# A change to a kernel

A Trainium2 kernel in raw Bass. Each change is traced through the code before it is run; then its result is given, and at the end why.

## The inputs

From the reference program:

~~~python
D_MODEL = 1024
BATCH = 1
SEQ = 256
DEPTH = 2
N_A_LAYERS = DEPTH // 2
N_B_LAYERS = DEPTH - N_A_LAYERS
N_DENSE = (DEPTH + 1) // 2
N_MOE = DEPTH // 2
D_RNN = D_MODEL
RNN_BLOCKS = 8
RNN_BLOCK_W = D_RNN // RNN_BLOCKS
CONV_W = 4
LRU_C = 8.0
HEAD_DIM = 64
N_Q_HEADS = D_MODEL // HEAD_DIM
N_KV_HEADS = 4
GROUP = N_Q_HEADS // N_KV_HEADS
WINDOW = 128
BLOCK = 128
ROPE_THETA = 10000.0
D_FF = 3 * D_MODEL
N_EXPERTS = 8
TOP_K = 2
D_FF_EXPERT = 7 * D_MODEL // 2
EPS = 1e-6
F32 = jnp.float32
kernel_name = "hybrid_rglru_yoco_swa_sink_moe"
~~~

The reference program's inputs, by name, type and shape:

~~~text
x: float32 [1, 256, 1024]
c: float32 [1, 1024]
positions: int32 [1, 256]
ada_w: float32 [2, 1024, 6144]
ada_b: float32 [2, 6144]
mix_norm: float32 [2, 1024]
ffn_norm: float32 [2, 1024]
a_w_in: float32 [1, 1024, 2048]
a_conv_w: float32 [1, 4, 1024]
a_conv_b: float32 [1, 1024]
a_gx_w: float32 [1, 8, 128, 128]
a_gx_b: float32 [1, 1024]
a_ga_w: float32 [1, 8, 128, 128]
a_ga_b: float32 [1, 1024]
a_lambda: float32 [1, 1024]
a_w_out: float32 [1, 1024, 1024]
kv_norm: float32 [1024]
kv_ada_w: float32 [1024, 2048]
kv_ada_b: float32 [2048]
w_kv: float32 [1024, 512]
k_norm: float32 [64]
b_w_q: float32 [1, 1024, 1024]
b_q_norm: float32 [1, 64]
b_sinks: float32 [1, 16]
b_w_o: float32 [1, 1024, 1024]
f_w_gu: float32 [1, 1024, 6144]
f_w_down: float32 [1, 3072, 1024]
m_router: float32 [1, 1024, 8]
m_w_gu: float32 [1, 8, 1024, 7168]
m_w_down: float32 [1, 8, 3584, 1024]
~~~

## The kernel

This version passes the check below. Parts that the changes do not touch are left out, as marked.

~~~python
import math
from contextlib import ExitStack
import concourse.bass as bass
from concourse import mybir
F32 = mybir.dt.float32
I32 = mybir.dt.int32
F32R = mybir.dt.float32r
ALU = mybir.AluOpType
ACT = mybir.ActivationFunctionType
AX = mybir.AxisListType
P = 128
D = 1024
SEQ = 256
KC = D // P
# ... lines 15 to 18 left out
HD = 64
NH = D // HD
NKV = 4
EPS = 1e-6
LRU_C = 8.0
CAP = 128
NBLK = -(-SEQ // CAP)
RING = 7
WB = 4
SLOT = 4096
UC = 512
PAIRS_DENSE = D_FF // (2 * P)
# ... lines 31 to 35 left out
class Signal:
    def __init__(self, sem):
        self.sem, self.n = sem, 0
    def up(self, ins):
        ins.then_inc(self.sem, 1)
        self.n += 1
def build(nc, x, c, positions, inv_freq, ada_w, ada_b, mix_norm, ffn_norm, a_w_in, a_conv_w, a_conv_b,
# ... lines 43 to 45 left out
    with ctx:
        def sb(name, shape, dt=F32):
            return ctx.enter_context(nc.sbuf_tensor(name, shape, dt))
        def sem(name):
            return ctx.enter_context(nc.semaphore(name))
        ring = [sb(f"ring{i}", [P, SLOT]) for i in range(RING)]
        xT = sb("xT", [P, KC, SEQ])
        A = sb("A", [P, KC, SEQ])
        cols = sb("cols", [P, 224])
        mod = sb("mod", [P, 112])
        aff = sb("aff", [P, 40])
        gate1 = sb("gate1", [P, 32])
        cact = sb("cact", [P, 8])
# ... lines 59 to 64 stand in the diff
        before = sb("before", [P, P])
        mask = sb("mask", [P, 3 * P])
        iota = sb("iota", [P, NBLK * CAP])
        rms = sb("rms", [P, SEQ])
        rstd = sb("rstd", [P, SEQ])
# ... lines 70 to 97 left out
        bank = [ctx.enter_context(nc.psum_tensor(f"bank{i}", [P, 512], F32)) for i in range(8)]
        with ExitStack() as region:
            def shared(name, shape, dt=F32):
                return region.enter_context(nc.sbuf_tensor(name, shape, dt))
            H = shared("H", [P, KC, SEQ])
            G = shared("G", [P, KC, SEQ])
            B = shared("B", [P, KC, SEQ])
            C = shared("C", [P, KC, SEQ])
            Dd = shared("Dd", [P, KC, SEQ])
            dup = shared("dup", [P, 1024])
            PT = shared("PT", [P, 2, 512])
            rtmp = shared("rtmp", [P, UC])
            kT = shared("kT", [P, NKV, SEQ])
            vt = shared("vt", [P, NB, NKV * HD])
# ... lines 112 to 123 stand in the diff
            xh = shared("xh", [P, 2, KC, CAP], F32R)
            xl = shared("xl", [P, 2, KC, CAP], F32R)
            hs = shared("hs", [P, UC])
            hh = shared("hh", [P, 4, CAP], F32R)
# ... lines 128 to 130 left out
        ada_acc = lambda v: (sqb if v % 4 < 2 else qw)[:, v % 2, :]
# ... lines 132 to 145 left out
        gates, pos, msk = rt[:, 9, :, 0:E], rt[:, 10, :, 0:E], rt[:, 11, :, 0:E]
        CA_BIAS, CA_MIX = 0, 112
        CB = P
        CB_FFN, CB_KVN, CB_CONVW, CB_CONVB, CB_GXB, CB_GAB, CB_LAM, CB_C = (
# ... lines 150 to 154 left out
        ring_full = [sem(f"ring_full{i}") for i in range(RING)]
        consts = sem("consts")
# ... lines 157 to 162 stand in the diff
        ada_mm = sem("ada_mm")
        ada_done = sem("ada_done")
        cact_ready = sem("cact_ready")
        mod_ready = sem("mod_ready")
        dve_step = sem("dve_step")
        act_step = sem("act_step")
        x_new = sem("x_new")
        sq_done = sem("sq_done")
        stat_mm = sem("stat_mm")
        rms_done = sem("rms_done")
        xn_done = sem("xn_done")
        h_done = sem("h_done")
        conv_done = sem("conv_done")
        lam_a = sem("lam_a")
        lam_d = sem("lam_d")
        lru_a = sem("lru_a")
        lru_var = sem("lru_var")
        lru_beta = sem("lru_beta")
        mix_done = sem("mix_done")
        fx_ready = sem("fx_ready")
        fh_ready = sem("fh_ready")
        fl_ready = sem("fl_ready")
        dhi_ready = sem("dhi_ready")
        dlo_ready = sem("dlo_ready")
        dense_used = sem("dense_used")
# ... lines 188 to 256 left out
        def cols_of(w, c0):
            src = w.rearrange("(k p) n -> p k n", p=P)[:, :, c0:c0 + UC]
            return [(lambda s: s[:, 0:KC * UC].rearrange("p (k n) -> p k n", k=KC), src)]
# ... lines 260 to 269 left out
        def unit(name, parts, used_by):
            name_of[name] = len(units)
            units.append(parts)
# ... lines 273 to 283 stand in the diff
                for t in range(GROUPS):
                    for kind in ("g", "u"):
# ... lines 286 to 300 left out
        dense_steps = list(step_order(PAIRS_DENSE))
# ... lines 302 to 308 left out
        def dense_pair_time(n):
            return next((dense_steps[m][0] for m in range(n + 1, DSTEPS) if dense_steps[m][1] == 0), PAIRS_DENSE)
        def ada_beside(t):
            n = ADA_IN_DENSE
# ... lines 313 to 333 stand in the diff
            if t % 2:
# ... lines 335 to 348 stand in the diff
            s = (u - U0) % RING
            sofar[s] += 16 * len(units[u])
            full_at.append((s, sofar[s]))
# ... lines 352 to 354 left out
        for u in range(U0, len(units)):
            s = (u - U0) % RING
            sofar[s] += 16 * len(units[u])
            full_at.append((s, sofar[s]))
# ... lines 359 to 374 stand in the diff
            reg = eng.alloc_register(f"job_{eng.engine.name}")
            eng.reg_mov(reg, E)
            most = eng.value_load(cnt_i[0:1, E:E + 1], min_val=0, max_val=SEQ)
            with eng.If(most > CAP):
                with eng.Fori(0, E) as e:
                    n = eng.value_load(cnt_i[0:1, bass.ds(e, 1)], min_val=0, max_val=SEQ)
                    for b in range(1, NBLK):
                        with eng.If(n > b * CAP):
                            j = eng.snap(reg, min_val=E, max_val=E * NBLK)
                            job(j, e, b, **how)
                            eng.reg_add(reg, reg, 1)
        def dense_raw(t, part):
            row = part if part < 4 else 2 * (t % 2) + part - 4
            s = full_at[name_of[("gu", t) if part < 4 else ("down", t // 2)]][0]
# ... lines 389 to 394 stand in the diff
                (pa_rows, 112, mix_norm.rearrange("l n -> (l n)")), (pb_rows, 0, ffn_norm.rearrange("l n -> (l n)")),
                (pb_rows, 16, kv_norm), (pb_rows, 24, a_conv_w[0].rearrange("l n -> (l n)")),
# ... lines 397 to 401 left out
        def _(sp):
# ... lines 403 to 406 left out
            for u, parts in enumerate(units):
# ... lines 408 to 410 left out
                for dst, src in parts:
                    sp.dma_start(dst(ring[s]), src).then_inc(ring_full[s], 16)
            sp.wait_ge(y_added, 16 * E)
            def job(j, e, blk=0):
                gu = m_w_gu[0][bass.ds(e, 1)].rearrange("o r n -> (o r) n")
                down = m_w_down[0][bass.ds(e, 1)].rearrange("o r n -> (o r) n")
                for i, (kind, t) in enumerate(job_units):
                    sp.wait_ge(lo_ready, j * STEPS + (4 * (i - RING) + 4))
                    for dst, src in moe_part(gu, down, kind, t):
                        sp.dma_start(dst(ring[i % RING]), src).then_inc(ring_full[i % RING], 16)
# ... lines 421 to 430 left out
        def _(pool):
# ... lines 432 to 448 left out
            do(nc.gpsimd.iota(iota_i[:, :], pattern=[[1, NBLK * CAP]], base=0, channel_multiplier=0))
            do(nc.gpsimd.tensor_copy(iota[:, :], iota_i[:, :]))
# ... lines 451 to 456 stand in the diff
                    nc.gpsimd.tensor_scalar(pick(n, e), iota[:, 0:CAP], rank[:, 0, n, e:e + 1], None,
# ... lines 458 to 466 left out
            def scatter(e):
# ... lines 468 to 472 left out
                nc.gpsimd.indirect_dma_start(
                    out=out[0], out_offset=bass.IndirectOffsetOnAxis(ap=lst_i[:, e:e + 1], axis=0),
                    in_=y[:, :], in_offset=None, compute_op=ALU.add).then_inc(y_added, 16)
# ... lines 476 to 485 left out
        def _(act):
            step = Signal(act_step)
            def then(ins, signal=None):
                s = signal or step
                s.up(ins)
                act.wait_ge(s.sem, s.n)
# ... lines 492 to 496 left out
            act.dma_start(inv_bc[:, :], inv_freq.to_broadcast([P, HD // 2])).then_inc(misc_in, 16)
            act.dma_start(kg[:, :], k_norm[None, :].to_broadcast([P, HD])).then_inc(misc_in, 16)
            act.dma_start(qg[:, :], b_q_norm.to_broadcast([P, HD])).then_inc(misc_in, 16)
            act.dma_start(sinks[:, :], b_sinks.to_broadcast([P, NH])).then_inc(misc_in, 16)
            act.dma_start(rt_w[:, :, :], m_router[0].rearrange("(k p) e -> p k e", p=P)).then_inc(misc_in, 16)
            act.wait_ge(consts, CONSTS)
# ... lines 503 to 514 stand in the diff
                        act.wait_ge(xn_done, 4 * q + k // 2 + 1)
                        then(nc.scalar.activation(dst[:, k, :], A[:, k, :], ACT.Identity, scale=aff[:, a0 + k:a0 + k + 1],
                                                  bias=mod[:, sh0 + k:sh0 + k + 1]), h_sig)
            norm(0, [(H, 0, 0)])
            la = Signal(lam_a)
            then(nc.scalar.activation(lru[:, 0, :], cols[:, CB_LAM:CB_LAM + 8], ACT.Abs), la)
# ... lines 521 to 566 stand in the diff
                    after(act, gl_ready, m)
                    for i in range(2):
                        nc.scalar.activation(silu[:, i, :], bank[i][:, 0:SEQ], ACT.Silu).then_inc(silu_done, 1)
                if (part == 1 and t) or (m == PAIRS_DENSE - 1 and part == 4):
                    act.wait_ge(hid_done, m + 1)
                    nc.scalar.activation(gh[:, m % 2, :, :], silu[:, :, :], ACT.Copy).then_inc(gh_ready, 1)
# ... lines 573 to 576 left out
            then(nc.scalar.activation(cos2[:, :, 0:32], turn[:, :, :], ACT.Sin, scale=-1.0, bias=half_pi[:, 0:1]), ra)
            norm(2, [(H, 16, 48), (C, 24, 64)])
# ... lines 579 to 585 stand in the diff
                if T >= 2:
                    act.wait_ge(ss_done, T - 1)
                then(nc.scalar.activation(sqb[:, T % 2, 0:w], bank[a % 2][:, 0:w], ACT.Square), qs)
            def roots(T):
                nh = 4 if T < 2 else 8
                act.wait_ge(ss_done, T + 1)
                then(nc.scalar.activation(ssq[:, T % 2, 0:nh], ssq[:, T % 2, 0:nh], ACT.Sqrt, scale=1.0 / HD,
                                          bias=eps[:, 0:1]), rq)
# ... lines 594 to 639 left out
            def take(g, b, signal, at):
                act.wait_ge(signal, at)
                for i in range(2):
                    nc.scalar.activation(xh[:, b, 4 * i:4 * i + 4, :],
                                         bank[3 + 3 * i][:, :].rearrange("p (k s) -> p k s", k=4),
                                         ACT.Copy).then_inc(xh_ready, 1)
            def xrow_out(n):
                act.wait_ge(xrow_tp, n + 1)
                row = (y, xg)[n]
                for i in range(2):
                    ins = nc.scalar.activation(row[:, 512 * i:512 * i + 512], bank[3 + 3 * i][:, :], ACT.Copy)
                    ins.then_inc(xrow_done, 1)
# ... lines 652 to 676 left out
            for n, (kind, e, t, part) in enumerate(moe_steps):
                q = GROUPS * e + t
                if part == 0:
                    slot, at = full_at[U0 + n // 4]
                    act.wait_ge(ring_full[slot], at)
                if n >= WB:
                    act.wait_ge(step_used, n - WB + 1)
                nc.scalar.activation(whi[:, n % WB, :], moe_raw(n), ACT.Copy).then_inc(hi_ready, 1)
# ... lines 685 to 700 left out
            def job(j, e, blk=0):
                take(j, 0, xg_mm, j + (2 - E))
                for n, (kind, _, t, part) in enumerate(job_steps):
                    if part == 0:
                        i = n // 4
                        act.wait_ge(ring_full[i % RING],
                                    j * per_job + (sofar[i % RING] - E * per_job + 16 * (i // RING + 1)))
                    act.wait_ge(step_used, j * STEPS + (n - WB + 1))
                    nc.scalar.activation(whi[:, n % WB, :], moe_raw(n), ACT.Copy).then_inc(hi_ready, 1)
# ... lines 710 to 718 left out
                nc.scalar.activation(selT[:, :], bank[7][:, 0:SEQ], ACT.Copy).then_inc(selT_ready, 1)
# ... lines 720 to 722 left out
        def _(dve):
            step = Signal(dve_step)
            v_ = nc.vector
            def then(ins, signal=None):
                s = signal or step
                s.up(ins)
                dve.wait_ge(s.sem, s.n)
            dve.wait_ge(par_tp, 1)
            then(v_.tensor_copy(cols[:, 0:P + NB_ROWS], bank[5][:, 0:P + NB_ROWS]), Signal(cols_ready))
            xs = Signal(x_new)
# ... lines 733 to 737 left out
            def affine(a0, sc0, g0, signal=None):
                then(v_.scalar_tensor_tensor(out=aff[:, a0:a0 + 8], in0=mod[:, sc0:sc0 + 8], scalar=1.0,
                                             in1=cols[:, g0:g0 + 8], op0=ALU.add, op1=ALU.mult), signal)
# ... lines 741 to 748 stand in the diff
                w = ring[slot][:, 0:KC * UC].rearrange("p (k n) -> p k n", k=KC)[:, k, :]
                if k == 0:
                    if v >= 4:
                        dve.wait_ge(ada_mm, v - 3)
                    dve.wait_ge(ring_full[slot], at)
# ... lines 754 to 760 stand in the diff
                                      ALU.add), ad)
                if v == 3:
                    affine(0, 8, CA_MIX, mr)
                elif v == 5:
                    gate(0, 16)
                elif v == 9:
                    affine(8, 32, CB_FFN, mr)
                elif v == 11:
                    gate(1, 40)
                elif v == 15:
                    affine(16, 56, CB_KVN)
                elif v == 19:
                    affine(24, 72, CA_MIX + 8, mr)
                elif v == 21:
                    gate(2, 80)
                elif v == 25:
                    affine(32, 96, CB_FFN + 8, mr)
                elif v == 27:
                    gate(3, 104)
            xn = Signal(xn_done)
            def norm(q):
                dve.wait_ge(rms_done, q + 1)
                then(v_.reciprocal(rstd[:, :], rms[:, :]))
                for i in range(4):
# ... lines 785 to 797 stand in the diff
            then(v_.tensor_scalar(lru[:, 4, :], lru[:, 2, :], -1.0, None, ALU.add))
            then(v_.tensor_scalar(lru[:, 5, :], lru[:, 4, :], 0.0, None, ALU.is_equal))
            then(v_.tensor_tensor(lru[:, 4, :], lru[:, 4, :], lru[:, 5, :], ALU.add))
# ... lines 801 to 818 left out
            for edge, op in ((3.1415925, ALU.min), (-3.1415925, ALU.max)):
                last = v_.tensor_scalar(ang[:, :, :], ang[:, :, :], edge, None, op)
                if op == ALU.min:
# ... lines 822 to 856 stand in the diff
                    between(T - T0)
                    dve.wait_ge(acc_full[T % 2], T // 2 + 1)
                    for a in range(2):
                        k = 2 * (T - T0) + a
                        ins = v_.scalar_tensor_tensor(out=xT[:, k, :], in0=bank[T % 2][:, SEQ * a:SEQ * a + SEQ],
                                                      scalar=gate1[:, 8 * g + k:8 * g + k + 1], in1=xT[:, k, :],
                                                      op0=ALU.mult, op1=ALU.add)
                        if a == 0:
# ... lines 865 to 886 stand in the diff
                        dve.wait_ge(silu_done, 2 * m + i + 1)
                        ins = v_.tensor_tensor(silu[:, i, :], silu[:, i, :], bank[i][:, SEQ:2 * SEQ], ALU.mult)
                    ins.then_inc(hid_done, 1)
                if (part == 1 and t) or (m == PAIRS_DENSE - 1 and part == 4):
                    dve.wait_ge(gh_ready, m + 1)
                    v_.tensor_tensor(gl[:, m % 2, :, :], silu[:, :, :], gh[:, m % 2, :, :].bitcast(F32),
                                     ALU.subtract).then_inc(gl_ready, 1)
# ... lines 894 to 901 left out
            dve.wait_ge(dense_used, DSTEPS)
# ... lines 903 to 910 left out
            then(v_.tensor_scalar(sin2[:, :, 0:32], sin2[:, :, 32:64], -1.0, None, ALU.mult))
# ... lines 912 to 918 stand in the diff
                q_ = qw[:, T % 2, 0:w].rearrange("p (h d) -> p h d", d=HD)
                dve.wait_ge(qsq_done, T + 1)
                if k_task:
# ... lines 922 to 925 left out
                ins = v_.tensor_tensor(q_, ps, gain, ALU.mult)
                ins.then_inc(acc_free[a % 2], 1)
                dve.wait_ge(acc_free[a % 2], ACC_FREE_AT[a])
# ... lines 929 to 967 left out
            for h in range(NH):
                if h + 2 < NH:
# ... lines 970 to 976 stand in the diff
            R = lambda i: rt[:, i, :, 0:E]
# ... lines 978 to 1007 left out
            def select(g, e, blk):
                after(dve, xg_mm, g)
                for n in range(NB):
                    ins = v_.tensor_scalar(sel[:, n, :], iota[:, blk * CAP:(blk + 1) * CAP],
                                           rt[:, 10, n, bass.ds(e, 1)], rt[:, 11, n, bass.ds(e, 1)],
                                           ALU.is_equal, ALU.mult)
                ins.then_inc(sel_ready, 1)
            def rest(g, b):
                for i in range(2):
                    dve.wait_ge(xh_ready, g * 2 + (i + 1))
                    v_.tensor_tensor(xl[:, b, 4 * i:4 * i + 4, :],
                                     bank[3 + 3 * i][:, :].rearrange("p (k s) -> p k s", k=4),
                                     xh[:, b, 4 * i:4 * i + 4, :].bitcast(F32), ALU.subtract).then_inc(xl_ready, 1)
            def hidden_lo(q, hi=hh, lo=hl):
                dve.wait_ge(hh_ready, q + 1)
                v_.tensor_tensor(lo[:, :, :], bank[2][:, :].rearrange("p (i s) -> p i s", i=4),
                                 hi[:, :, :].bitcast(F32), ALU.subtract).then_inc(hl_ready, 1)
            def product(q, at):
                dve.wait_ge(step_used, at)
# ... lines 1027 to 1063 left out
            def job(j, e, blk=0):
                select(j + (1 - E), e, blk)
                for b in range(NB):
                    ins = v_.tensor_scalar(selg[:, b, :], iota[:, blk * CAP:(blk + 1) * CAP],
                                           rt[:, 10, b, bass.ds(e, 1)], rt[:, 9, b, bass.ds(e, 1)],
                                           ALU.is_equal, ALU.mult)
                ins.then_inc(selg_ready, 1)
                rest(j, 0)
                for n, (kind, _, t, part) in enumerate(job_steps):
                    dve.wait_ge(hi_ready, j * STEPS + (n + 1))
                    v_.tensor_tensor(wlo[:, n % WB, :], moe_raw(n), whi[:, n % WB, :].bitcast(F32),
                                     ALU.subtract).then_inc(lo_ready, 1)
# ... lines 1076 to 1083 left out
                for n in range(NB):
                    dve.wait_ge(orow_in, j * 32 + (16 * (n + 1) - 32 * E))
                    for i in range(2):
                        dve.wait_ge(back_mm, j * 4 + (2 * n + i + 1 - 4 * E))
                        half = slice(512 * i, 512 * i + 512)
                        then_x(v_.tensor_tensor(sg, bank[(2, 3, 6, 7)[2 * n + i]][:, :], g2row[:, half], ALU.mult),
                               j * 4 + (2 * n + i + 1 - 4 * E))
                        v_.tensor_tensor(orow[:, half], orow[:, half], sg, ALU.add).then_inc(orow_done, 1)
                        dve.wait_ge(orow_done, j * 4 + (2 * n + i + 1 - 4 * E))
                dve.wait_ge(orow_out, j * 32 + (32 - 32 * E))
            def then_x(ins, at):
                ins.then_inc(orow_mul, 1)
                dve.wait_ge(orow_mul, at)
            more_jobs(dve, job)
        @block.tensor
        def _(pe):
            mm = nc.tensor.matmul
# ... lines 1101 to 1113 left out
            def arrived(name):
                s, at = full_at[name_of[name]]
                pe.wait_ge(ring_full[s], at)
                return ring[s]
            def columns(name):
                return arrived(name)[:, 0:KC * UC].rearrange("p (k n) -> p k n", k=KC)
            tasks = [0]
            def acc_bank():
                T = tasks[0]
                tasks[0] += 1
# ... lines 1124 to 1150 stand in the diff
                for tk in range(2):
                    T, b = acc_bank()
                    for a in range(2):
                        i = 2 * tk + a
                        for k in range(KC):
                            if ready is not None and tk == 0 and a == 0:
                                pe.wait_ge(ready, r0 + k + 1)
                            last = mm(b[:, SEQ * a:SEQ * a + SEQ], w[:, k, i * P:(i + 1) * P], src[:, k, :],
# ... lines 1159 to 1186 stand in the diff
                mm(o, hi, xs[1], start=False, stop=False, skip_group_check=True)
                return mm(o, lo, xs[0], start=False, stop=stop, skip_group_check=True)
            for n, (t, part) in enumerate(dense_steps):
# ... lines 1190 to 1193 left out
                pe.wait_ge(dlo_ready, n + 1)
                if part < 4:
                    for a in range(2):
                        k = 2 * part + a
                        if t == 0:
                            pe.wait_ge(fl_ready, k + 1)
                        for c in range(4):
                            half, i = c // 2, c % 2
# ... lines 1202 to 1209 left out
                last.then_inc(dense_used, 1)
# ... lines 1211 to 1217 left out
            for n in range(NB):
                T, b = acc_bank()
                for k in range(KC):
                    if n == 0:
                        pe.wait_ge(h_done, 8 + k + 1)
                    last = mm(b[:, :], H[:, k, n * P:(n + 1) * P], w_kv_[:, k, :], start=k == 0, stop=k == KC - 1)
                last.then_inc(acc_full[T % 2], 1)
            def to_T(T):
# ... lines 1226 to 1228 left out
                for i in range(4):
                    src = (kdup[:, T, :, :, :].rearrange("p h t d -> p (h t d)") if T < 2 else qw[:, T % 2, :])
# ... lines 1231 to 1233 left out
            pe.wait_ge(h_done, 24)
            for hf in range(2):
                wq = columns(("q", hf))
                for n in range(NB):
# ... lines 1238 to 1240 left out
                    last.then_inc(acc_full[T % 2], 1)
# ... lines 1242 to 1244 left out
            def scores(h):
                lo, k, g = HD * (h % 2), h // 2, h // (NH // NKV)
# ... lines 1247 to 1447 left out
~~~

## The check

Each version is built for the chip and then run in the instruction-level simulator with its race detector on. The run must end, and the outputs must be finite and agree with the reference within bounds. A version can fail by a data race, a semaphore race, a deadlock, NaN or inf, wrong values, a read of memory that it has not written, or a refusal by the build. The simulator fills memory that was never written with NaN and refuses most reads of bytes that still belong to an earlier tile.

## Change 1, to the kernel above

~~~diff
--- before.py
+++ after.py
@@ -59,6 +59,7 @@
         lru = sb("lru", [P, 8, 8])
         s8 = lru[:, 7, :]
         eps = sb("eps", [P, 1])
+        idle = sb("idle", [P, 1])
         ident = sb("ident", [P, P])
         ones = sb("ones", [P, P])
         mean_w = sb("mean_w", [P, P])
@@ -112,12 +113,12 @@
             sqb = shared("sqb", [P, 2, UC])
             qw = shared("qw", [P, 2, UC])
         with ExitStack() as region:
+            dhi = shared("dhi", [P, WB, 1024], F32R)
             fh = shared("fh", [P, KC, SEQ], F32R)
-            dhi = shared("dhi", [P, WB, 1024], F32R)
+            fl = shared("fl", [P, KC, SEQ], F32R)
             dlo = shared("dlo", [P, WB, 1024], F32R)
             gh = shared("gh", [P, 2, 2, SEQ], F32R)
             gl = shared("gl", [P, 2, 2, SEQ], F32R)
-            fl = shared("fl", [P, KC, SEQ], F32R)
         with ExitStack() as region:
             whi = shared("whi", [P, WB, 1024], F32R)
             wlo = shared("wlo", [P, WB, 1024], F32R)
@@ -157,6 +158,14 @@
         par_tp = sem("par_tp")
         cols_ready = sem("cols_ready")
         x_tp = sem("x_tp")
+        xb_full = sem("xb_full")
+        gate_full = sem("gate_full")
+        gate_free = sem("gate_free")
+        yb_full = sem("yb_full")
+        yb_free = sem("yb_free")
+        out_full = sem("out_full")
+        pool_step = sem("pool_step")
+        pool_sum = sem("pool_sum")
         acc_full = [sem(f"acc_full{b}") for b in range(2)]
         acc_free = [sem(f"acc_free{b}") for b in range(2)]
         ada_sum = sem("ada_sum")
@@ -273,11 +282,19 @@
             last_use.append(used_by)
         def task_end(T):
             return acc_full[T % 2], ACC_FULL_AT[T]
-        ACC_FULL_AT = {T: T // 2 + 1 for T in range(30)}
+        ACC_FULL_AT = {T: T // 2 + 1 for T in range(10)}
         ADA_IN_DENSE = 15
-        ADA_ON_PE = 1
+        ADA_ON_PE = (0, 1)
+        ADA_ON_POOL = (5, 7, 9)
+        ADA3_ON_DVE = KC // 2
+        def pool_sum_at(v):
+            return sum(u <= v for u in ADA_ON_POOL)
         def ada_sum_at(v):
-            return v + 1 if v < ADA_ON_PE else v
+            return v + 1 - sum(u <= v for u in ADA_ON_PE + ADA_ON_POOL)
+        def ada_used(v):
+            if v in ADA_ON_PE or v == 3:
+                return ada_mm, v + 1
+            return (pool_sum, pool_sum_at(v)) if v in ADA_ON_POOL else (ada_sum, ada_sum_at(v))
         def moe_order(experts):
             prev = None
             for e in range(experts):
@@ -313,21 +330,24 @@
             return range(10 + n * t // PAIRS_DENSE, 10 + n * (t + 1) // PAIRS_DENSE)
         def ada_unit(v):
             w, v0 = (ada_w[0], 0) if v < 12 else (kv_ada_w, 12) if v < 16 else (ada_w[1], 16)
-            unit(("ada", v), cols_of(w, (v - v0) * UC), (ada_mm, v + 1) if v == ADA_ON_PE else (ada_sum, ada_sum_at(v)))
+            unit(("ada", v), cols_of(w, (v - v0) * UC), ada_used(v))
         for v in range(4):
             ada_unit(v)
-        for i in range(3):
-            unit(("in", i), cols_of(a_w_in[0], i * UC), task_end(2 * i + 1))
+        for i in range(2):
+            unit(("in", i), cols_of(a_w_in[0], i * UC), (xb_full, 2 * i + 2))
+        ada_unit(4)
         unit("gates", [
             (lambda s: s[:, 0:1024].rearrange("p (k n) -> p k n", k=8), a_ga_w[0].rearrange("b c d -> c b d")),
             (lambda s: s[:, 1024:2048].rearrange("p (k n) -> p k n", k=8), a_gx_w[0].rearrange("b c d -> c b d"))],
-            task_end(13))
-        for v in range(4, 6):
+            (gate_full, KC))
+        ada_unit(5)
+        for i in range(2):
+            unit(("in", 2 + i), cols_of(a_w_in[0], (2 + i) * UC), (yb_full, 2 * i + 2))
+        for v in (6, 7):
             ada_unit(v)
-        unit(("in", 3), cols_of(a_w_in[0], 3 * UC), task_end(15))
         for i in range(2):
-            unit(("out", i), cols_of(a_w_out[0], i * UC), task_end(17 + 2 * i))
-        for v in range(6, 10):
+            unit(("out", i), cols_of(a_w_out[0], i * UC), (out_full, 4 * i + 4))
+        for v in (8, 9):
             ada_unit(v)
         for t in range(PAIRS_DENSE):
             unit(("gu", t), gate_up_of(f_w_gu[0], D_FF, t), (dlo_ready, dense_steps.index((t, 3)) + 1))
@@ -335,14 +355,14 @@
                 unit(("down", t // 2), down_of(f_w_down[0], t // 2), (dlo_ready, dense_steps.index((t, 5)) + 1))
             for v in ada_beside(t):
                 ada_unit(v)
-        unit("kv", cols_of(w_kv, 0), task_end(21))
+        unit("kv", cols_of(w_kv, 0), task_end(1))
         ada_unit(25)
         for i in range(2):
-            unit(("q", i), cols_of(b_w_q[0], i * UC), task_end(23 + 2 * i))
+            unit(("q", i), cols_of(b_w_q[0], i * UC), task_end(3 + 2 * i))
         for v in (26, 27):
             ada_unit(v)
         for i in range(2):
-            unit(("o", i), cols_of(b_w_o[0], i * UC), task_end(27 + 2 * i))
+            unit(("o", i), cols_of(b_w_o[0], i * UC), task_end(7 + 2 * i))
         U0 = len(units)
         full_at, sofar = [], [0] * RING
         for u in range(U0):
@@ -359,16 +379,14 @@
         job_units = [job_steps[n][:3:2] for n in range(0, STEPS, 4)]
         assert len(job_units) == UNITS and UNITS % RING == 0 and len(moe_steps) == E * STEPS
         per_job = 16 * UNITS // RING
-        acc_tasks = 30
-        ACC_FREE_AT = {T: T // 2 + 1 for T in range(16)} | {T: 9 + (T - 20) // 2 for T in range(20, 26)}
+        acc_tasks = 10
+        ACC_FREE_AT = {T: T // 2 + 1 for T in range(6)}
         def after(eng, sem, v):
             if not isinstance(v, int) or v > 0:
                 eng.wait_ge(sem, v)
         def wait_free(eng, T):
-            if 16 <= T < 20:
-                eng.wait_ge(x_new, 4 + T - 16 + 1)
-            elif T >= 26:
-                eng.wait_ge(x_new, 12 + T - 26 + 1)
+            if T >= 6:
+                eng.wait_ge(x_new, 12 + T - 6 + 1)
             else:
                 eng.wait_ge(acc_free[T % 2], ACC_FREE_AT[T])
         def more_jobs(eng, job, **how):
@@ -389,6 +407,11 @@
             return ring[s][:, 1024 * row:1024 * (row + 1)]
         def moe_raw(n):
             return ring[(n // 4) % RING][:, 1024 * (n % 4):1024 * (n % 4 + 1)]
+        xb_bank = lambda T: bank[T % 2]
+        yb_bank = lambda T: bank[(6, 7, 0, 1)[T]]
+        gate_bank = lambda k: bank[(4, 5)[k % 2]]
+        out_half = lambda a: bank[4 + a // 2][:, SEQ * (a % 2):SEQ * (a % 2) + SEQ]
+        stat_bank = lambda q: bank[0 if q == 1 else 4]
         CONSTS = 14
         rows = [(pb_rows, 88, c[0]),
                 (pa_rows, 0, ada_b[0]), (pa_rows, 48, kv_ada_b), (pa_rows, 64, ada_b[1]),
@@ -451,6 +474,23 @@
             do(nc.gpsimd.iota(tok_i[:, :, :], pattern=[[P, NB], [0, E]], base=0, channel_multiplier=1))
             do(nc.gpsimd.tensor_copy(tg[:, :, :, 0], tok_i[:, :, :]))
             assert made.n == CONSTS
+            step = Signal(pool_step)
+            def then(ins):
+                step.up(ins)
+                pool.wait_ge(pool_step, step.n)
+            pool.wait_ge(cact_ready, 1)
+            for v in ADA_ON_POOL:
+                slot, at = full_at[name_of[("ada", v)]]
+                w = ring[slot][:, 0:KC * UC].rearrange("p (k n) -> p k n", k=KC)
+                pool.wait_ge(ada_mm, v - 3)
+                pool.wait_ge(ring_full[slot], at)
+                then(nc.gpsimd.tensor_scalar(ada_acc(v), w[:, 0, :], cact[:, 0:1], None, ALU.mult))
+                for k in range(1, KC):
+                    then(nc.gpsimd.tensor_scalar(rtmp[:, :], w[:, k, :], cact[:, k:k + 1], None, ALU.mult))
+                    ins = nc.gpsimd.tensor_tensor(ada_acc(v), ada_acc(v), rtmp[:, :], ALU.add)
+                    if k < KC - 1:
+                        then(ins)
+                ins.then_inc(pool_sum, 1)
             pool.wait_ge(rank_ready, 1)
             for e in range(E):
                 for n in range(NB):
@@ -503,12 +543,15 @@
             act.wait_ge(cols_ready, 1)
             then(nc.scalar.activation(cact[:, :], cols[:, CB_C:CB_C + 8], ACT.Silu), Signal(cact_ready))
             h_sig, sqs, rmss = Signal(h_done), Signal(sq_done), Signal(rms_done)
+            def table(func):
+                then(nc.scalar.activation(idle[:, :], eps[:, :], func))
             def norm(q, affines):
+                table(ACT.Sqrt)
                 for i in range(4):
                     act.wait_ge(x_new, 4 * q + i + 1)
                     then(nc.scalar.activation(B[:, 2 * i:2 * i + 2, :], xT[:, 2 * i:2 * i + 2, :], ACT.Square), sqs)
                 act.wait_ge(stat_mm, q + 1)
-                then(nc.scalar.activation(rms[:, :], bank[4][:, 0:SEQ], ACT.Sqrt, bias=eps[:, 0:1]), rmss)
+                then(nc.scalar.activation(rms[:, :], stat_bank(q)[:, 0:SEQ], ACT.Sqrt, bias=eps[:, 0:1]), rmss)
                 act.wait_ge(mod_ready, q + 1)
                 for dst, a0, sh0 in affines:
                     for k in range(KC):
@@ -521,46 +564,46 @@
             then(nc.scalar.activation(lru[:, 1, :], lru[:, 0, :], ACT.Exp, scale=-1.0), la)
             act.wait_ge(lam_d, 1)
             then(nc.scalar.activation(lru[:, 3, :], lru[:, 2, :], ACT.Ln), la)
-            def gelu(T, i):
-                act.wait_ge(acc_full[T % 2], T // 2 + 1)
-                ins = nc.scalar.activation(B[:, 2 * i:2 * i + 2, :], bank[T % 2][:, :].rearrange("p (a n) -> p a n", a=2),
-                                           ACT.Gelu_apprx_tanh)
-                ins.then_inc(acc_free[T % 2], 1)
-                act.wait_ge(acc_free[T % 2], T // 2 + 1)
-            gelu(4, 0)
-            gelu(5, 1)
+            table(ACT.Sigmoid)
+            act.wait_ge(lam_d, 2)
+            gf, ls, bt, yf = Signal(gate_free), Signal(lru_a), Signal(lru_beta), Signal(yb_free)
             for k in range(KC):
-                T = 6 + k
-                act.wait_ge(acc_full[T % 2], T // 2 + 1)
-                then(nc.scalar.activation(A[:, k, :], bank[T % 2][:, 0:SEQ], ACT.Sigmoid,
+                act.wait_ge(gate_full, k + 1)
+                then(nc.scalar.activation(A[:, k, :], gate_bank(k)[:, 0:SEQ], ACT.Sigmoid,
                                           bias=cols[:, CB_GAB + k:CB_GAB + k + 1]))
-                ins = nc.scalar.activation(G[:, k, :], bank[T % 2][:, SEQ:2 * SEQ], ACT.Sigmoid,
-                                           bias=cols[:, CB_GXB + k:CB_GXB + k + 1])
-                ins.then_inc(acc_free[T % 2], 1)
-                act.wait_ge(acc_free[T % 2], T // 2 + 1)
-            act.wait_ge(lam_d, 2)
-            ls = Signal(lru_a)
-            for k in range(KC):
+                then(nc.scalar.activation(G[:, k, :], gate_bank(k)[:, SEQ:2 * SEQ], ACT.Sigmoid,
+                                          bias=cols[:, CB_GXB + k:CB_GXB + k + 1]), gf)
                 then(nc.scalar.activation(Dd[:, k, :], A[:, k, :], ACT.Tanh, scale=s8[:, k:k + 1]))
             for k in range(KC):
                 then(nc.scalar.activation(A[:, k, :], A[:, k, :], ACT.Exp, scale=s8[:, k:k + 1]), ls)
-            gelu(14, 2)
-            gelu(15, 3)
-            bt = Signal(lru_beta)
+            table(ACT.Sqrt)
             for k in range(KC):
                 act.wait_ge(lru_var, k + 1)
                 then(nc.scalar.activation(Dd[:, k, :], Dd[:, k, :], ACT.Sqrt, scale=-1.0), bt)
+            table(ACT.Gelu_apprx_tanh)
+            for i in range(4):
+                act.wait_ge(yb_full, i + 1)
+                then(nc.scalar.activation(B[:, 2 * i:2 * i + 2, :], yb_bank(i)[:, :].rearrange("p (a n) -> p a n", a=2),
+                                          ACT.Gelu_apprx_tanh), yf)
+            def dense_hi(n):
+                t, part = dense_steps[n]
+                if part == 0 or (part == 4 and t % 2 == 0):
+                    slot, at = full_at[name_of[("gu", t) if part == 0 else ("down", t // 2)]]
+                    act.wait_ge(ring_full[slot], at)
+                if n >= WB:
+                    act.wait_ge(dense_used, n - WB + 1)
+                else:
+                    act.wait_ge(mix_done, KC)
+                nc.scalar.activation(dhi[:, n % WB, :], dense_raw(t, part), ACT.Copy).then_inc(dhi_ready, 1)
+            for n in range(WB):
+                dense_hi(n)
             norm(1, [])
             for k in range(KC):
                 act.wait_ge(fx_ready, k + 1)
                 nc.scalar.activation(fh[:, k, :], A[:, k, :], ACT.Copy).then_inc(fh_ready, 1)
             for n, (t, part) in enumerate(dense_steps):
-                if part == 0 or (part == 4 and t % 2 == 0):
-                    slot, at = full_at[name_of[("gu", t) if part == 0 else ("down", t // 2)]]
-                    act.wait_ge(ring_full[slot], at)
                 if n >= WB:
-                    act.wait_ge(dense_used, n - WB + 1)
-                nc.scalar.activation(dhi[:, n % WB, :], dense_raw(t, part), ACT.Copy).then_inc(dhi_ready, 1)
+                    dense_hi(n)
                 m = t - 1 if part < 4 else t
                 if (part == 0 and t) or (m == PAIRS_DENSE - 1 and part == 4):
                     act.wait_ge(dense_used, dense_steps.index((m, 3)) + 1)
@@ -579,7 +622,7 @@
             qs, rq, qk = Signal(qsq_done), Signal(rq_done), Signal(qkT_done)
             def squares(T):
                 w = 256 if T < 2 else UC
-                a = 20 + T
+                a = T
                 act.wait_ge(acc_full[a % 2], a // 2 + 1)
                 if T == 1:
                     act.wait_ge(ada_mm, 26)
@@ -741,8 +784,8 @@
             def gate(i, g0):
                 then(v_.tensor_scalar(gate1[:, 8 * i:8 * i + 8], mod[:, g0:g0 + 8], 1.0, None, ALU.add))
             asum = Signal(ada_sum)
-            def ada_chunks(v):
-                for k in range(KC):
+            def ada_chunks(v, lo=0, hi=KC):
+                for k in range(lo, hi):
                     ada_chunk(v, k)
             def ada_chunk(v, k):
                 slot, at = full_at[name_of[("ada", v)]]
@@ -754,7 +797,7 @@
                     then(v_.tensor_scalar(ada_acc(v), w, cact[:, 0:1], None, ALU.mult))
                 else:
                     then(v_.scalar_tensor_tensor(out=ada_acc(v), in0=w, scalar=cact[:, k:k + 1], in1=ada_acc(v),
-                                                 op0=ALU.mult, op1=ALU.add), asum if k == KC - 1 else None)
+                                                 op0=ALU.mult, op1=ALU.add), asum if k == (ADA3_ON_DVE if v == 3 else KC) - 1 else None)
             def ada(v):
                 dve.wait_ge(ada_mm, v + 1)
                 then(v_.tensor_tensor(mod[:, 4 * v:4 * v + 4], bank[2 + v % 2][:, 0:4], cols[:, 4 * v:4 * v + 4],
@@ -785,13 +828,14 @@
                     then(v_.tensor_tensor(A[:, 2 * i:2 * i + 2, :], xT[:, 2 * i:2 * i + 2, :],
                                           rstd[:, None, :].to_broadcast([P, 2, SEQ]), ALU.mult), xn)
             dve.wait_ge(cact_ready, 1)
-            ada_chunks(0)
             norm(0)
+            ada(0)
             ada_chunks(2)
-            ada(0)
-            ada_chunks(3)
-            for v in range(1, 4):
+            ada(1)
+            ada_chunks(3, 0, ADA3_ON_DVE)
+            for v in range(2, 4):
                 ada(v)
+            ada_chunks(4)
             ld = Signal(lam_d)
             dve.wait_ge(lam_a, 2)
             then(v_.tensor_scalar(lru[:, 2, :], lru[:, 1, :], 1.0, None, ALU.add), ld)
@@ -822,35 +866,39 @@
                     then(last)
             then(last, Signal(rope_d))
             cv = Signal(conv_done)
-            for k in range(KC):
-                T, half = k // 2, bank[(k // 2) % 2][:, SEQ * (k % 2):SEQ * (k % 2) + SEQ]
-                if k % 2 == 0:
-                    dve.wait_ge(acc_full[T % 2], T // 2 + 1)
+            var, mxd = Signal(lru_var), Signal(mix_done)
+            def conv(k):
+                T, half = k // 2, xb_bank(k // 2)[:, SEQ * (k % 2):SEQ * (k % 2) + SEQ]
+                dve.wait_ge(xb_full, T + 1)
                 w = [cols[:, CB_CONVW + 8 * t + k:CB_CONVW + 8 * t + k + 1] for t in range(4)]
                 then(v_.tensor_scalar(C[:, k, :], half, w[3], cols[:, CB_CONVB + k:CB_CONVB + k + 1], ALU.mult, ALU.add))
                 for lag in (1, 2, 3):
-                    ins = v_.scalar_tensor_tensor(out=C[:, k, lag:], in0=half[:, 0:SEQ - lag], scalar=w[3 - lag],
-                                                  in1=C[:, k, lag:], op0=ALU.mult, op1=ALU.add)
-                    if lag < 3:
-                        then(ins)
-                    elif k % 2 == 0:
-                        then(ins, cv)
-                    else:
-                        ins.then_inc(acc_free[T % 2], 1)
-                        dve.wait_ge(acc_free[T % 2], T // 2 + 1)
-                        if T < 2:
-                            ada_chunks(4 + T)
-            var, mxd = Signal(lru_var), Signal(mix_done)
+                    then(v_.scalar_tensor_tensor(out=C[:, k, lag:], in0=half[:, 0:SEQ - lag], scalar=w[3 - lag],
+                                                 in1=C[:, k, lag:], op0=ALU.mult, op1=ALU.add), cv if lag == 3 else None)
+            def gated(k):
+                dve.wait_ge(gate_free, k + 1)
+                then(v_.tensor_tensor(G[:, k, :], G[:, k, :], C[:, k, :], ALU.mult))
+            for k in range(4):
+                conv(k)
+            ada(4)
+            for k in range(4, 8):
+                conv(k)
+                if k % 2:
+                    ada_chunks(6, 0, 3) if k == 5 else ada_chunks(6, 3)
+            for k in range(KC):
+                gated(k)
+            for v in (5, 6):
+                ada(v)
             for k in range(KC):
                 dve.wait_ge(lru_a, k + 1)
                 then(v_.tensor_tensor(lt[:, k % 2, :], A[:, k, :], A[:, k, :], ALU.mult))
                 then(v_.scalar_tensor_tensor(out=Dd[:, k, :], in0=lt[:, k % 2, :], scalar=1.0, in1=Dd[:, k, :],
                                              op0=ALU.add, op1=ALU.mult), var)
             for k in range(KC):
-                then(v_.tensor_tensor(G[:, k, :], G[:, k, :], C[:, k, :], ALU.mult))
                 dve.wait_ge(lru_beta, k + 1)
                 then(v_.tensor_tensor(G[:, k, :], G[:, k, :], Dd[:, k, :], ALU.mult))
                 then(v_.tensor_tensor_scan(C[:, k, :], A[:, k, :], G[:, k, :], 0.0, ALU.mult, ALU.add))
+                dve.wait_ge(yb_free, k // 2 + 1)
                 then(v_.tensor_tensor(C[:, k, :], C[:, k, :], B[:, k, :], ALU.mult), mxd)
             def residual(T0, g, between=lambda i: None):
                 for T in range(T0, T0 + 4):
@@ -865,22 +913,38 @@
                             then(ins)
                         else:
                             then(ins, xs)
-            for v in range(4, 6):
+            def dense_lo(n):
+                dve.wait_ge(dhi_ready, n + 1)
+                v_.tensor_tensor(dlo[:, n % WB, :], dense_raw(*dense_steps[n]), dhi[:, n % WB, :].bitcast(F32),
+                                 ALU.subtract).then_inc(dlo_ready, 1)
+            ada(7)
+            ada_chunks(8)
+            for n in range(WB):
+                dense_lo(n)
+            for v in (8, 9):
                 ada(v)
-            residual(16, 0, lambda i: ada_chunks(6 + i))
-            for v in range(6, 10):
-                ada(v)
-            norm(1)
             for k in range(KC):
-                v_.tensor_scalar(A[:, k, :], A[:, k, :], aff[:, 8 + k:9 + k], mod[:, 24 + k:25 + k],
-                                 ALU.mult, ALU.add).then_inc(fx_ready, 1)
-            for k in range(KC):
-                dve.wait_ge(fh_ready, k + 1)
-                v_.tensor_tensor(fl[:, k, :], A[:, k, :], fh[:, k, :].bitcast(F32), ALU.subtract).then_inc(fl_ready, 1)
+                dve.wait_ge(out_full, k + 1)
+                then(v_.scalar_tensor_tensor(out=xT[:, k, :], in0=out_half(k), scalar=gate1[:, k:k + 1],
+                                             in1=xT[:, k, :], op0=ALU.mult, op1=ALU.add), xs if k % 2 else None)
+            dve.wait_ge(rms_done, 2)
+            then(v_.reciprocal(rstd[:, :], rms[:, :]))
+            def normed(i):
+                then(v_.tensor_tensor(A[:, 2 * i:2 * i + 2, :], xT[:, 2 * i:2 * i + 2, :],
+                                      rstd[:, None, :].to_broadcast([P, 2, SEQ]), ALU.mult))
+            normed(0)
+            for i in range(4):
+                for k in (2 * i, 2 * i + 1):
+                    v_.tensor_scalar(A[:, k, :], A[:, k, :], aff[:, 8 + k:9 + k], mod[:, 24 + k:25 + k],
+                                     ALU.mult, ALU.add).then_inc(fx_ready, 1)
+                if i < 3:
+                    normed(i + 1)
+                for k in (2 * i, 2 * i + 1):
+                    dve.wait_ge(fh_ready, k + 1)
+                    v_.tensor_tensor(fl[:, k, :], A[:, k, :], fh[:, k, :].bitcast(F32), ALU.subtract).then_inc(fl_ready, 1)
             for n, (t, part) in enumerate(dense_steps):
-                dve.wait_ge(dhi_ready, n + 1)
-                v_.tensor_tensor(dlo[:, n % WB, :], dense_raw(t, part), dhi[:, n % WB, :].bitcast(F32),
-                                 ALU.subtract).then_inc(dlo_ready, 1)
+                if n >= WB:
+                    dense_lo(n)
                 m = t - 1 if part < 4 else t
                 if (part == 0 and t) or (m == PAIRS_DENSE - 1 and part == 4):
                     for i in range(2):
@@ -912,7 +976,7 @@
             norm(2)
             ss, rp = Signal(ss_done), Signal(rope_done)
             def qk(T):
-                k_task, n, a = T < 2, T % 2, 20 + T
+                k_task, n, a = T < 2, T % 2, T
                 nh = 4 if k_task else 8
                 w = nh * HD
                 ps = bank[a % 2][:, 0:w].rearrange("p (h d) -> p h d", d=HD)
@@ -970,7 +1034,7 @@
                     scores(h + 2)
                 probs(h)
             dve.wait_ge(qk_tp, 6)
-            residual(26, 2, lambda i: ada_chunks(26 + i) if i < 2 else None)
+            residual(6, 2, lambda i: ada_chunks(26 + i) if i < 2 else None)
             norm(3)
             for v in (26, 27):
                 ada(v)
@@ -1124,27 +1188,35 @@
                 if T >= 2:
                     wait_free(pe, T - 2)
                 return T, bank[T % 2]
-            def stats(q):
-                for k in range(KC):
-                    if k % 2 == 0:
-                        pe.wait_ge(sq_done, 4 * q + k // 2 + 1)
-                    last = mm(bank[4][:, 0:SEQ], mean_w[:, :], B[:, k, :], start=k == 0, stop=k == KC - 1)
-                last.then_inc(stat_mm, 1)
+            def stats(q, pairs=range(4)):
+                for i in pairs:
+                    pe.wait_ge(sq_done, 4 * q + i + 1)
+                    for k in (2 * i, 2 * i + 1):
+                        last = mm(stat_bank(q)[:, 0:SEQ], mean_w[:, :], B[:, k, :], start=k == 0, stop=k == KC - 1)
+                if k == KC - 1:
+                    last.then_inc(stat_mm, 1)
+            def ada_direct(v, k0, stop):
+                w = columns(("ada", v))
+                for i in range(UC // P):
+                    for k in range(k0, KC):
+                        last = mm(bank[2 + v % 2][:, i:i + 1], w[:, k, i * P:(i + 1) * P], cact[:, k:k + 1],
+                                  start=k == k0 and i == 0, stop=stop and k == KC - 1, skip_group_check=True)
+                return last
             def ada(v):
                 if v >= 2:
                     pe.wait_ge(ada_done, v - 1)
-                if v == ADA_ON_PE:
-                    w = columns(("ada", v))
-                    for i in range(UC // P):
-                        for k in range(KC):
-                            last = mm(bank[2 + v % 2][:, i:i + 1], w[:, k, i * P:(i + 1) * P], cact[:, k:k + 1],
-                                      start=k == 0, stop=k == KC - 1)
-                    last.then_inc(ada_mm, 1)
+                if v in ADA_ON_PE:
+                    ada_direct(v, 0, True).then_inc(ada_mm, 1)
                     return
-                pe.wait_ge(ada_sum, ada_sum_at(v))
+                if v == 3:
+                    ada_direct(v, ADA3_ON_DVE, False)
+                if v in ADA_ON_POOL:
+                    pe.wait_ge(pool_sum, pool_sum_at(v))
+                else:
+                    pe.wait_ge(ada_sum, ada_sum_at(v))
                 for i in range(UC // P):
                     last = mm(bank[2 + v % 2][:, i:i + 1], ada_acc(v)[:, i * P:(i + 1) * P], ones[:, 0:1],
-                              start=True, stop=True)
+                              start=v != 3, stop=True, skip_group_check=v == 3)
                 last.then_inc(ada_mm, 1)
             def project(name, src, ready=None, r0=0):
                 w = columns(name)
@@ -1159,28 +1231,74 @@
                                       start=k == 0, stop=k == KC - 1)
                     last.then_inc(acc_full[T % 2], 1)
             stats(0)
+            pe.wait_ge(cact_ready, 1)
             for v in range(4):
                 ada(v)
-            for i in range(3):
-                project(("in", i), H, h_done if i == 0 else None)
-            w = arrived("gates")
-            for k in range(KC):
-                T, b = acc_bank()
-                if k % 2 == 0:
-                    pe.wait_ge(conv_done, k // 2 + 1)
-                else:
-                    wait_free(pe, k // 2)
-                mm(b[:, 0:SEQ], w[:, k * P:(k + 1) * P], C[:, k, :], start=True, stop=True)
-                mm(b[:, SEQ:2 * SEQ], w[:, 1024 + k * P:1024 + (k + 1) * P], C[:, k, :], start=True,
-                   stop=True).then_inc(acc_full[T % 2], 1)
-            project(("in", 3), H)
-            for v in range(4, 6):
+            def pairs(name, tk, b, src, first=False):
+                w = columns(name)
+                for a in range(2):
+                    i = 2 * tk + a
+                    for k in range(KC):
+                        if first and a == 0:
+                            pe.wait_ge(h_done, k + 1)
+                        last = mm(b[:, SEQ * a:SEQ * a + SEQ], w[:, k, i * P:(i + 1) * P], src[:, k, :],
+                                  start=k == 0, stop=k == KC - 1)
+                return last
+            def mix_in(T):
+                if T >= 2:
+                    pe.wait_ge(conv_done, 2 * (T - 1))
+                pairs(("in", T // 2), T % 2, xb_bank(T), H, T == 0).then_inc(xb_full, 1)
+            def side_in(T):
+                if T >= 2:
+                    pe.wait_ge(conv_done, KC)
+                pairs(("in", 2 + T // 2), T % 2, yb_bank(T), H).then_inc(yb_full, 1)
+            def gates(k):
+                w = arrived("gates")
+                pe.wait_ge(conv_done, k + 1)
+                if k >= 2:
+                    pe.wait_ge(gate_free, k - 1)
+                mm(gate_bank(k)[:, 0:SEQ], w[:, k * P:(k + 1) * P], C[:, k, :], start=True, stop=True)
+                mm(gate_bank(k)[:, SEQ:2 * SEQ], w[:, 1024 + k * P:1024 + (k + 1) * P], C[:, k, :], start=True,
+                   stop=True).then_inc(gate_full, 1)
+            def mix_out(a, k):
+                w = columns(("out", a // 4))
+                i = a % 4
+                return mm(out_half(a), w[:, k, i * P:(i + 1) * P], C[:, k, :], start=k == 0 and a % 2 == 0,
+                          stop=k == KC - 1, skip_group_check=True)
+            mix_in(0)
+            mix_in(1)
+            ada(4)
+            mix_in(2)
+            for k in range(2):
+                gates(k)
+            mix_in(3)
+            for k in range(2, 4):
+                gates(k)
+            side_in(0)
+            for k in range(4, 6):
+                gates(k)
+            side_in(1)
+            for k in range(6, KC):
+                gates(k)
+            for v in (5, 6):
                 ada(v)
-            for i in range(2):
-                project(("out", i), C, mix_done if i == 0 else None)
-                for v in (6 + 2 * i, 7 + 2 * i):
-                    ada(v)
-            stats(1)
+            side_in(2)
+            side_in(3)
+            ada(7)
+            pe.wait_ge(yb_free, 2)
+            for k in range(KC - 2):
+                pe.wait_ge(mix_done, k + 1)
+                for a in range(KC):
+                    mix_out(a, k)
+            for v in (8, 9):
+                ada(v)
+            pe.wait_ge(mix_done, KC)
+            for a in range(KC):
+                mix_out(a, KC - 2)
+                mix_out(a, KC - 1).then_inc(out_full, 1)
+                if a % 2 and a > 2:
+                    stats(1, [a // 2 - 1])
+            stats(1, [3])
             def stationary_split(o, w, xs, start, stop):
                 hi, lo = dhi[:, w[0], w[1]:w[1] + P], dlo[:, w[0], w[1]:w[1] + P]
                 mm(o, hi, xs[0], start=start, stop=False, skip_group_check=True)
~~~

### Trace

1. Hunks in order.
 - `idle` [P,1] is added.
 - The dense region is reordered: `dhi`, `fh`, `fl`, `dlo`, `gh`, `gl`.
 - Eight semaphores are added: `xb_full`, `gate_full`, `gate_free`, `yb_full`, `yb_free`, `out_full`, `pool_step`, `pool_sum`.
 - Ada chunks are split among PE (0, 1, half of 3), Pool (5, 7, 9) and DVE. The ring units are reordered, and acc tasks shrink from 30 to 10.
 - Bank maps are new: xb on 0/1, yb on 6/7/0/1, gates on 4/5, out on 4 to 7, statistic 1 on bank 0.
 - Pool gains an ada loop using `rtmp`.
 - ACT gains `table` and an early `dense_hi`; gelu moves late.
 - DVE is reordered, with an early `dense_lo` and a per-column output residual.
 - PE is interleaved, with k-outer `mix_out`.

2. Overlay bytes. H is 0–8192, G to 16384, B to 24576, C to 32768, Dd to 40960, `dup` to 45056, PT to 49152, `rtmp` to 51200, kT to 55296, vt to 57344, then `sqb` and `qw`. The new dense region puts `dhi` on H and G, `fh` on B, `fl` on C, `dlo` on Dd, `dup` and PT, `gh` on `rtmp` and half of kT, and `gl` on the rest up to 57344. `sqb` and `qw` stay clear.

3. Is the early `dhi` write safe? `dense_hi` for n < 4 does `act.wait_ge(mix_done, KC)`. DVE's last mix step waits `yb_free` 4, which needs `yb_full` 4, so PE is done with H. DVE's scan has finished G. B is still live for the squares, but `fh` is written only after `fx_ready`, behind `rms_done` 2 and `stat_mm` 2. `fl` over C comes after DVE has waited `out_full` 8. `dlo` over Dd follows `dhi_ready`, hence `mix_done` 8. The overlays hold.

4. Ada counters. `ada_sum_at` gives v=2→1, 3→2, 4→3, 6→4, 8→5, 10→6, which matches DVE's increment order 2, 3, 4, 6, 8. Pool gives 5→1, 7→2, 9→3. Accumulators: v=5 is `sqb[1]`, 7 is `qw[1]`, 9 is `sqb[1]`. Pool waits `ada_mm` 2, 4 and 6; `qw[1]` was last read by ada(3), the fourth `ada_mm`, and `sqb[1]` by ada(5), the sixth. `rtmp` is rewritten for the next v after a completed later Pool instruction, and each core works on its own partitions throughout. `gh` over `rtmp` follows PE's ada(9), which waits `pool_sum` 3.

5. Ada 3 on PE. `ada_direct(3, 4, False)` starts once, at i=0, k=4; columns 1 to 3 find cleared bits and overwrite. The ones-matmuls then add with `start=v != 3`, which is False. DVE sums k=0..3 and signals at k=3. The value is whole.

6. Ring order for a deadlock: 0–3 ada0–3, 4/5 in0/in1, 6 ada4, 7 gates, 8 ada5, 9/10 in2/in3, 11/12 ada6/ada7, 13/14 out0/out1, 15/16 ada8/ada9, 17 gu0. Unit 7 needs `ada_mm` 1, 9 needs `ada_sum` 1, 10 needs `ada_mm` 4, 11 `xb_full` 2, 12 `xb_full` 4, 14 `gate_full` 8, 15 `pool_sum` 1, 16 `yb_full` 2, 17 `yb_full` 4. PE's ada(3) needs `ada_done` 2; DVE runs ada(0) and ada(1) before it sums half of 3. DVE's ada(4) sits after conv(3), which needs only `xb_full` 2, and PE's ada(4) follows `mix_in(1)`. PE's ada(7) needs `ada_done` 6, and DVE does 5 and 6 before the variances. ACT's `dense_hi(0)` needs gu0, and `yb_full` 4 comes before `mix_done` 8. No cycle appears.

7. Input banks. `mix_in(2)` waits `conv_done` 2 and `mix_in(3)` waits 4, so bank 0 or 1 has been fully read. `conv` waits `xb_full` T+1, raised only after both halves. `gates(k)` waits `gate_free` k-1, so bank 4 or 5 is read before reuse. `side_in(2)` waits `conv_done` 8. All of these hand over whole banks.

8. Output accumulation. For k=0, a=0 starts bank 4 and a=1 goes without start onto cleared bits. For k=0..5 all eight halves are accumulated, after `yb_free` 2; `mix_done` 1 comes after every `gated`, hence `gate_free` 8. The sums are right.

9. Output hand-over. PE then runs, for each a, `mix_out(a, KC - 2)` and `mix_out(a, KC - 1).then_inc(out_full, 1)`. DVE runs `dve.wait_ge(out_full, k + 1)` and reads `out_half(k)`. With `out_half(a)` = `bank[4 + a // 2]`, a=0 and a=1 share bank 4.
 First trip: after a=0, `out_full` is 1. DVE may read bank 4, columns 0–255, on all 128 partitions. PE goes straight on to a=1 and writes bank 4, columns 256–511, on all 128 partitions.
 Does any wait separate them? PE's next DVE-dependent wait is in `stats(1, [a // 2 - 1])`, reached only when `a % 2 and a > 2`, so after a=3. DVE waits only for count 1. Nothing orders the pair.

10. Can DVE really be there in time? Before this it runs `ada(8)` and `ada(9)`; the latter waits `ada_mm` 10, raised by PE just before the final loop. DVE's add and any gate are short, and `mix_done` 8 was already raised by DVE. PE needs four matmuls of 256 columns to finish a=0 and a=1, so DVE is normally waiting at `out_full` 1 when it rises. The pattern repeats: k=2 against a=3 in bank 5, k=4 against a=5 in bank 6, k=6 against a=7 in bank 7. Bytes are disjoint, but the Trainium skill's PSUM page says a TensorE write and a VectorE read in one bank and quadrant collide even at disjoint columns, and that the hardware does not arbitrate.

11. Remaining places. Bank 0 for `stats(1)` follows the gelu read of it, through `mix_done` 8. The pair calls 0, 1, 2, 3 cover all eight chunks, and `stat_mm` rises only at k=7. Tasks 0–9 restart consistently: counts T//2+1, and x_new 13 onward for T ≥ 6. `table` reads `eps` after `CONSTS`.

12. Values, ring order and overlays close. The finding is step 9: reader and writer in one PSUM bank with no edge, likely overlapping on the first trip. The remaining uncertainty is whether the check objects to disjoint columns; it names bank conflicts among its data races. The forecast is a PSUM bank conflict between DVE's read of `out_half(0)` and PE's matmul into `out_half(1)`.

Verdict before the run: it fails with a data race (chance of passing: 30 in 100).

### Result

The version failed with a data race.

~~~text
PsumBankConflict: PSUM bank conflict (core 0): DVE READ(bank4) and the earlier PE WRITE(bank4) both use PSUM bank 4, partitions 0-31, and nothing orders them: the earlier instruction is PE instruction #334 and engine DVE is only synchronized with PE instructions through #332.
Prior Instruction I-8343 :  PE Matmult wait:S[ring_full4]>=32 out=[dt.float32@bank4_set+256:[[512, 128], [1, 256]]] in=[dt.float32@C_set+1792:[[2048, 128], [1, 256]], dt.float32@ring4_set+3712:[[4096, 128], [1, 128]]] start_tensor_calc=False stop_tensor_calc=True tile_size=(128, 128) tile_position=(0, 0)  update:S[out_full]++1
Current Instruction I-4487 : DVE TensorScalarPtr wait:S[out_full]>=1 out=[dt.float32@xT_set:[[2048, 128], [1, 256]]] in=[dt.float32@bank4_set:[[512, 128], [1, 256]], dt.float32@gate1_set:[[32, 128], [1, 1]], dt.float32@xT_set:[[2048, 128], [1, 256]]] op0=AluOpType.mult reverse0=False op1=AluOpType.add reverse1=False apply_transpose=False is_tensor_scalar_addr=False is_scalar_tensor_tensor=True is_tensor_tensor_scan=False negate_second_output=False  update:S[dve_step]++1
~~~

## Trying a fix

Step 9 found this fault: the DVE read of `bank4` waits `out_full` at 1, while the reported PE write at `bank4_set+256` is the a=1 matmul, which raises the count to 2. A repair must make each read wait for both halves of its bank.

~~~diff
--- before.py
+++ after.py
@@ -925,5 +925,5 @@
                 ada(v)
             for k in range(KC):
-                dve.wait_ge(out_full, k + 1)
+                dve.wait_ge(out_full, 2 * (k // 2) + 2)
                 then(v_.scalar_tensor_tensor(out=xT[:, k, :], in0=out_half(k), scalar=gate1[:, k:k + 1],
                                              in1=xT[:, k, :], op0=ALU.mult, op1=ALU.add), xs if k % 2 else None)
~~~

The waits become 2, 2, 4, 4, 6, 6, 8, 8, so PE has left each bank before DVE reads it. PE enters `stats(1, [0])` only after a=3, and its squares need `out_full` 2, so no cycle forms; the later pairs need 4, 6 and 8. Statistic 1 uses bank 0, and the other new bank hand-overs already cover both halves. The remaining risk is a later fault in lines that the first run never reached. Chance of passing: 83 in 100.

The patched version deadlocked.

~~~text
DeadlockException: Deadlock detected!
simulate(): machine quiescent with 56 timeline(s) still parked — deadlock:
  core 0 I-10315: parked on DeviceAcquire { device: Engine { engine: PE, component: WAIT_STAGE }, role: OTHER, parts: DeviceParts { mask: 65535, mode: 0 } }
  core 0 I-10315: parked on SemWait { wait: SyncWait { sync_type: semaphore, id: 138, ant_name: Some("h_done"), wait_mode: sem_ge_imm, wait_value: Some(9), wait_reg: None }, receive_overhead_ns: 29 }
  core 0 I-10317: parked on DeviceAcquire { device: Engine { engine: PE, component: WAIT_STAGE }, role: OTHER, parts: DeviceParts { mask: 65535, mode: 0 } }
  core 0 I-10319: parked on DeviceAcquire { device: Engine { engine: PE, component: WAIT_STAGE }, role: OTHER, parts: DeviceParts { mask: 65535, mode: 0 } }
[cut]
~~~

### A second try, on top of the first

The bank conflict is gone, and a second fault that it hid now shows. PE is parked on `h_done` 9, the first wait of the key/value matmuls, `8 + k + 1` at k=0. ACT raises it in `norm(2, ...)` only after `xn_done` reaches `4 * q + k // 2 + 1`, which is 9. DVE's `norm` raises `xn_done` four times a call. The change replaced DVE's `norm(1)` by `normed(i)`, whose `then` carries no signal, so it counts on `dve_step`. After DVE's `norm(2)` the count is therefore 8, and ACT never passes 9. A repair must supply the four missing increments. Adding `xn` in `normed` keeps every later index `4 * q` true; altering ACT's waits would need a special case for q=2 and q=3.

~~~diff
--- before.py
+++ after.py
@@ -932,5 +932,5 @@
             def normed(i):
                 then(v_.tensor_tensor(A[:, 2 * i:2 * i + 2, :], xT[:, 2 * i:2 * i + 2, :],
-                                      rstd[:, None, :].to_broadcast([P, 2, SEQ]), ALU.mult))
+                                      rstd[:, None, :].to_broadcast([P, 2, SEQ]), ALU.mult), xn)
             normed(0)
             for i in range(4):
~~~

`xn_done` now stands at 4, 8 and 12 after the first three normalizations, so ACT's waits 9 to 12 are met and `h_done` can pass 9. DVE still waits for each of these increments itself, through `xs`-style counting in `then`, so no order is lost. `x_new`, `sq_done`, `stat_mm`, `rms_done` and `mod_ready` keep their four-phase counts. The risk left is in the renumbered tasks 0 to 9, which had not run before. Chance of passing: 84 in 100.

The patched version passed the check.

Both runs bear the two causes out: with the first patch the bank conflict no longer appeared, and the deadlock followed; with `xn` added the check passed. The patch cures the fault by real ordering, though the patched version was not run on a chip. DVE gives up reading an even column while PE fills the other half of its bank. Counts 1, 3, 5 and 7 of `out_full` are now waited on nowhere; the ring's 4 and 8 still hold. The printed lines show no other place to mend. The word "must" is too strong in both tries: PE could instead wait for DVE's read before it fills the other half of the bank, and ACT's waits on `xn_done` could instead be renumbered.

## Why change 1 failed

The rule, from the message and the Trainium skill's PSUM page, is that two engines must be ordered per bank and quadrant, not per byte. Before the change, `project` raised `acc_full` only after both halves, and `residual` waited for it. The page reports that a TensorE write against a VectorE read raises an error and can corrupt data even at disjoint columns, so a chip is exposed too (not run).

The second rule: a wait with a computed index needs every increment that the index assumes, so inlined code must raise what its helper raised, or the waits that count on it must be renumbered.

The trace in hindsight. The forecast was right, and step 9 decided it. One clause of step 12 is false: it says that the check names bank conflicts among its data races, but the check as printed names only a data race and never mentions banks; only the result shows that it counts them. Step 12's doubt is thereby settled: the check does object to disjoint columns. The trace also has a gap: step 6 ends with "No cycle appears", but it looked for a deadlock mainly through the ring, and no step counted `xn_done` after DVE's `norm(1)` was removed. The first try's run showed that deadlock, and the patched version lacks it. Step 2 took `NB` as 2, a value set in left-out lines.

To carry over. When a matmul result is handed over in finer pieces, check that every write to the same PSUM bank and quadrant is ordered before or after the other engine's read, whichever columns it touches. When a helper call is replaced by inlined code, recount every semaphore the helper raised.
